# A change to a kernel

A Trainium2 kernel in raw Bass. Each change is traced through the code before it is run; then its result is given, and at the end why.

## The inputs

From the reference program:

~~~python
D_MODEL = 1024
BATCH = 1
SEQ = 256
DEPTH = 2
HEAD_DIM = 64
MIX_WIDTH = D_MODEL
DIFF_WIDTH = MIX_WIDTH // 2
MOBA_WIDTH = MIX_WIDTH - DIFF_WIDTH
DIFF_HEADS = DIFF_WIDTH // (2 * HEAD_DIM)
DIFF_V_DIM = 2 * HEAD_DIM
MOBA_HEADS = MOBA_WIDTH // HEAD_DIM
PROJ_WIDTH = 3 * DIFF_WIDTH + 3 * MOBA_WIDTH
N_BIAS_HEADS = DIFF_HEADS + MOBA_HEADS
D_FF = ((8 * D_MODEL // 3 + 127) // 128) * 128
CONV_WIDTH = 3
DIFF_Q_BLOCK = 128
MOBA_BLOCK = 256
MOBA_TOPK = 3
MOBA_Q_CHUNK = 64
REL_BUCKETS = 32
REL_MAX_EXACT = REL_BUCKETS // 2
REL_MAX_DISTANCE = 1024
NORM_EPS = 1e-6
GRID_W = 64
CTX_LEN = 256
CONV_W = 1024
CONV_K = 3
N_HEADS = 8
N_KV_HEADS = 2
HEAD_DIM_2 = 128
GROUP = N_HEADS // N_KV_HEADS
Q_BLOCK = 128
ROPE_THETA = 10000.0
ROPE_AXIS_DIM = HEAD_DIM_2 // 2
ROPE_PAIRS = ROPE_AXIS_DIM // 2
ATTN_SCALE = HEAD_DIM_2 ** -0.5
GLA_HEADS = 4
GLA_DK = D_MODEL // 2
GLA_DV = D_MODEL
GLA_DKH = GLA_DK // GLA_HEADS
GLA_DVH = GLA_DV // GLA_HEADS
GLA_RANK = 16
def setup_inputs(seed=0):
    out = dict(first_inputs(seed))
    for name, value in second_inputs(seed + 1).items():
        if name != "x":
            out[name + "_2"] = value
    return out
def setup_inputs(seed=0):
    import zlib
    import numpy as np
    out = dict(_drawn_inputs(seed))
    spreads = {}
    factors = {'qk_norm_g': 3.873,
     'diff_subln_g': 4.694,
     'ln_ffn_g': 3.244,
     'conv_b': 3.219,
     'g_post_2': 16.659,
     'q_norm_g_2': 33.803,
     'k_norm_g_2': 30.843,
     'b_decay_fwd_2': 21.482,
     'b_decay_bwd_2': 8.0,
     'gla_norm_g_2': 32.101,
     'b_gate_2': 8.0}
    for name, (base, spread) in spreads.items():
        noise = np.random.default_rng([zlib.crc32(name.encode()), seed]).standard_normal(out[name].shape)
        drawn = base * np.exp(spread * noise) if base else spread * noise
        out[name] = __import__('jax').numpy.asarray(drawn.astype(out[name].dtype))
    for name, factor in factors.items():
        out[name] = (out[name] * factor).astype(out[name].dtype)
    return out
~~~

## The kernel

This version passes the check below. Parts that the changes do not touch are left out, as marked.

~~~python
import concourse.bass as bass
from concourse import mybir
import math
import numpy as np
F32 = mybir.dt.float32
F32R = mybir.dt.float32r
U8 = mybir.dt.uint8
I32 = mybir.dt.int32
ALU = mybir.AluOpType
ACT = mybir.ActivationFunctionType
AX = mybir.AxisListType
ADD, SUB, MUL, MAX, MIN = ALU.add, ALU.subtract, ALU.mult, ALU.max, ALU.min
EPS = 1e-6
BUCKET_STARTS = list(range(17)) + [21, 27, 35, 46, 59, 77, 99, 128, 166, 216]
FF_TILES = 22
PCOLS = {}
_at = 0
for _name, _n in (("ln_attn", 16), ("ln_ffn", 16), ("qkg", 8), ("subg", 2), ("cw", 2 * 3 * 44), ("cb", 88),
                  ("c", 16), ("b_ada", 48), ("g_pre", 16), ("g_post", 16), ("cw2", 48), ("glag", 4),
                  ("b_gate", 48)):
    PCOLS[_name] = _at
    _at += _n
NPAR = _at
MARKS = []
LEVELS = (64, 32, 16, 8, 4, 2, 1)
class Engine:
    def __init__(self, name, sem):
        self.name, self.sem, self.count, self.todo, self.seen, self.n = name, sem, 0, [], {}, 0
    def wait(self, *tokens):
        for t in tokens:
            if t is None:
                continue
            sem, value = t
            key = id(sem)
            if self.seen.get(key, 0) < value:
                self.seen[key] = value
                self.todo.append(lambda e, s=sem, v=value: e.wait_ge(s, v))
    def run(self, fn, after=(), inc=True):
        self.wait(*after)
        self.n += 1
        if inc:
            self.count += 1
            self.todo.append(lambda e, f=fn, s=self.sem: f(e).then_inc(s, 1))
            return (self.sem, self.count)
        self.todo.append(fn)
        return None
    def last(self):
        return (self.sem, self.count) if self.count else None
class Dma:
    def __init__(self, sem):
        self.sem, self.count = sem, 0
    def start(self, eng, out, in_, after=()):
        eng.wait(*after)
        self.count += 16
        eng.todo.append(lambda e, o=out, i=in_, s=self.sem: e.dma_start(o, i).then_inc(s, 16))
        return (self.sem, self.count)
def V(ap, *dims, off=0):
    return bass.AP(ap.tensor, ap.offset + off, [list(ap.ap[0])] + [list(d) for d in dims])
def program(nc, order, A, sems, sb, banks, out):
    PE, AC, DV, PO, SP = (Engine(n, sems[n]) for n in ("pe", "act", "dve", "pool", "sp"))
    used = []
    MARKS.clear()
    def act(o, i, func, after=(), scale=1.0, bias=None, accum=None):
        kw = {}
        if bias is not None:
            kw["bias"] = bias
        if accum is not None:
            kw["accum_out"] = accum
        return AC.run(lambda e: e.activation(o, i, func, scale=scale, **kw), after)
    def tt(E, o, a, b, op, after=()):
        return E.run(lambda e: e.tensor_tensor(o, a, b, op), after)
    def ts(E, o, a, s1, s2, op0, op1, after=()):
        if op1 is None:
            return E.run(lambda e: e.tensor_scalar(o, a, s1, None, op0), after)
        return E.run(lambda e: e.tensor_scalar(o, a, s1, s2, op0, op1), after)
    def stt(o, a, s, b, op0, op1, after=()):
        return DV.run(lambda e: e.scalar_tensor_tensor(out=o, in0=a, scalar=s, in1=b, op0=op0, op1=op1), after)
    def copy(E, o, i, after=()):
        return E.run(lambda e: e.tensor_copy(o, i), after)
    def red(o, i, op, after=(), negate=None):
        return DV.run(lambda e: e.tensor_reduce(out=o, in_=i, axis=AX.X, op=op, negate=negate), after)
    def mm(o, l, r, start, stop, after=(), inc=False):
        PE.n += l.dtype == F32
        return PE.run(lambda e: e.matmul(o, l, r, start=start, stop=stop), after, inc)
    def tp(o, i, ident, after=(), inc=False):
        return PE.run(lambda e: e.transpose(o, i, ident), after, inc)
    def mark(label):
        MARKS.append((label, PE.n))
    def fence():
        return [e.last() for e in (PE, AC, DV, PO)]
    free = [[] for _ in range(8)]
    class Ring:
        def __init__(self, ids):
            self.ids, self.at = ids, 0
        def get(self):
            for _ in self.ids:
                b = self.ids[self.at % len(self.ids)]
                self.at += 1
                if free[b] is not None:
                    toks, free[b] = free[b], None
                    return b, banks[b], toks
            raise AssertionError("every bank of the ring is held")
    def let(b, *toks):
        free[b] = list(toks)
    NR, NS = 5, 4
# ... lines 106 to 111 left out
    def load_upto(n):
        while order is not None and st["load"] <= n and st["load"] < len(order):
            u = st["load"]
            if u >= NR and u - NR not in done_raw:
                return
            name, idx, cols, kind = order[u]
            s = u % NR
            loaded[u] = raw_dma[s].start(SP, sb["RAW"][:, s, 0:cols], A[name][idx, :, 0:cols], raw_free[s])
            st["load"] += 1
    def split_upto(n):
        while order is not None and st["split"] <= n and st["split"] < len(order):
# ... lines 123 to 145 left out
            st["split"] += 1
    def get_w(name, idx, cols=1024, kind="split"):
        used.append((name, idx, cols, kind))
        u = st["get"]
        st["get"] += 1
        if order is None:
            if kind == "raw":
                return sb["RAW"][:, 0, 0:cols], None, []
            return sb["SPH"][:, 0, 0:cols], sb["SPL"][:, 0, 0:cols], []
        assert order[u] == (name, idx, cols, kind)
        split_upto(u + NS + 1)
        hi, lo, s, q, toks = ready[u]
        return hi, lo, toks
    def put_w(tok, back=0):
        if order is None:
            return
        u = st["get"] - 1 - back
        _, _, s, q, _ = ready.pop(u)
        if s is not None:
            raw_free[s] = [tok]
            done_raw.add(u)
        else:
            spl_free[q] = [tok]
            held.discard(q)
    xdma, cdma = Dma(sems["xs"]), Dma(sems["cst"])
    xdma.start(AC, sb["XS"][:, 0, :], A["x"][0, 0:128, :])
    xdma.start(AC, sb["XS"][:, 1, :], A["x"][0, 128:256, :])
    xdma.start(AC, sb["IDENT"][:, :], A["ident"])
    T_x = xdma.start(AC, sb["PAR"][:, :], A["par"])
    for o, i in ((sb["TRI"][:, :], "tri"), (sb["MASKF"][:, :], "mask"), (sb["OH"][0:32, 0:384], "onehot"),
                 (sb["RB"][0:32, 0:12], "rel_bias"), (sb["MROW"][0:12, 0:384], "maskrow"), (sb["LAMR"][:, :], "lamr")):
        cdma.start(PO, o, A[i])
    T_const = cdma.start(PO, sb["XS"][:, 2:4, :], A["ctx"][0, :, :].rearrange("(t p) d -> p t d", p=128))
    IDENT = sb["IDENT"][:, :]
    t_mask = copy(DV, sb["MASK"][:, :], sb["MASKF"][:, :], [T_const])
    t_one = DV.run(lambda e: e.memset(sb["ONE"][:, :], 1.0))
    def par(name, i=0, n=1):
        c = PCOLS[name] + i
        return sb["PAR"][:, c:c + n]
    def rsqrt(dst, ss, inv, n, after=()):
        w = sb["RS"]
        xh, y, t = w[:, 0, 0:n], w[:, 1, 0:n], w[:, 2, 0:n]
        k = ts(DV, xh, ss, inv, EPS, MUL, ADD, after)
        k = ts(DV, t.bitcast(I32), xh.bitcast(I32), 1, None, ALU.logical_shift_right, None, [k])
        k = ts(DV, y.bitcast(I32), t.bitcast(I32), -1.0, float(0x5f3759df), MUL, ADD, [k])
        for i in range(3):
            k = tt(DV, t, y, y, MUL, [k])
            k = stt(t, t, -0.5, xh, MUL, MUL, [k])
            k = stt(dst if i == 2 else y, t, 1.5, y, ADD, MUL, [k])
        return k
    norm_prev = []
    def norm_T(tiles, XN, DG, ring, gain, after, done, split_ss=False):
        nt = len(tiles)
        prev = list(norm_prev)
        ks = []
        for i, t in enumerate(tiles):
            x, acc = sb["XS"][:, t, :], sb["SS"][:, i:i + 1]
            if i % 2 == 0:
                ks.append(act(XN[:, i, :], x, ACT.Square, list(after[i]) + prev, accum=acc))
            else:
                DV.wait(*after[i], *prev)
                ks.append(DV.run(lambda e, o=XN[:, i, :], x=x, acc=acc: e.scalar_tensor_tensor(
                    out=o, in0=x, scalar=1.0, in1=x, op0=MUL, op1=MUL, accum_out=acc)))
        dg = []
        k = rsqrt(sb["SS"][:, 4:4 + nt], sb["SS"][:, 0:nt], 1.0 / 1024, nt, ks + prev)
        for i in range(nt):
            dg.append(ts(DV, DG[:, i, :], IDENT, sb["SS"][:, 4 + i:5 + i], None, MUL, None, [k, T_x]))
        for kt in range(8):
            b, P, fr = ring.get()
            for i, t in enumerate(tiles):
                tk = mm(P[:, i * 128:(i + 1) * 128], sb["XS"][:, t, kt * 128:(kt + 1) * 128], DG[:, i, :],
                        True, True, fr + [dg[i]] + list(after[i]), inc=i == nt - 1)
            done.setdefault(kt, [])
            done[kt] += gain(kt, b, P, tk)
        norm_prev[:] = [tk, DV.last()]
    HH, HL = sb["HTH"], sb["HTL"]
    def group_T(P, col, hi, lo, n0, n1, after, xh=None, xl=None, hdone=None):
        xh, xl = xh or HH, xl or HL
        wh, wl = (a.rearrange("p (k c) -> p k c", k=8) for a in (hi, lo))
        o = P[:, col:col + n1 - n0]
        PE.wait(*after)
        hdone = hdone or {}
        for kt in range(8):
            PE.wait(*hdone.get(kt, ()))
            mm(o, wh[:, kt, :], xh[:, kt, n0:n1], kt == 0, False)
            mm(o, wh[:, kt, :], xl[:, kt, n0:n1], False, False)
            tk = mm(o, wl[:, kt, :], xh[:, kt, n0:n1], False, kt == 7, inc=kt == 7)
        return tk
    def group_N_gen(name, g, tiles, ring, hdone, res, xh=None, xl=None, by_tile=False):
# ... lines 235 to 237 left out
        def part(i, t, u, hi, lo):
            wh, wl = (a.rearrange("p (k c) -> p k c", k=2) for a in (hi, lo))
            P = got[i][1]
            PE.wait(*got[i][2])
            s = slice(t * 128, (t + 1) * 128)
            for j in range(2):
                kt = 2 * u + j
                PE.wait(*hdone.get(kt, ()))
                mm(P[:, :], xh[:, kt, s], wh[:, j, :], kt == 0, False)
                mm(P[:, :], xl[:, kt, s], wh[:, j, :], False, False)
                tk = mm(P[:, :], xh[:, kt, s], wl[:, j, :], False, kt == 7, inc=j == 1)
            return tk
        if by_tile:
# ... lines 251 to 253 left out
            for i, t in enumerate(tiles):
                for u, (hi, lo, wt) in enumerate(us):
                    PE.wait(*wt)
                    tk = part(i, t, u, hi, lo)
                    if i == n - 1:
# ... lines 259 to 262 left out
        for u in range(4):
            hi, lo, wt = get_w(name, g * 4 + u)
            PE.wait(*wt)
            toks = [part(i, t, u, hi, lo) for i, t in enumerate(tiles)]
            put_w(toks[-1])
# ... lines 268 to 270 left out
    def group_N(*a, **k):
        res = []
        drain(group_N_gen(*a, res, **k))
        return res
    def drain(g):
        for _ in g:
            pass
    def weave(main, side, ratio=1):
        live = True
        acc = 0.0
        for _ in main:
            acc += ratio
            while live and acc >= 1:
                acc -= 1
                try:
                    next(side)
                except StopIteration:
                    live = False
        if live:
            drain(side)
    lo4, hi4 = Ring([0, 1, 2, 3]), Ring([4, 5, 6, 7])
    ada_ring = lo4
    all8 = Ring(list(range(8)))
    b, P, fr = hi4.get()
    tk = mm(P[0:12, 0:384], sb["RB"][0:32, 0:12], sb["OH"][0:32, 0:384], True, True, [T_const], inc=True)
    t1 = tt(DV, sb["RROW"][0:12, :], P[0:12, 0:384], sb["MROW"][0:12, 0:384], ADD, [tk, T_const])
    let(b, t1)
    rd = Dma(sems["bias"])
    tr = rd.start(AC, A["rscr"], V(sb["RROW"][0:12, :], [0, 128], [1, 384]), [t1])
    src = A["rscr"]
    BIAS = sb["BIAS"]
    for part in range(3):
        o = 128 if part == 0 else (part - 1) * 128
        t_bias = rd.start(AC, BIAS[:, :, part * 128:(part + 1) * 128],
                          bass.AP(src.tensor, src.offset + 127 + o, [[383, 128], [128 * 384, 12], [1, 128]]), [tr])
    c, cs = par("c", 0, 16), sb["CS"]
    k = act(cs[:, 0, :], c, ACT.Tanh, [T_x], scale=0.5)
    k = stt(cs[:, 1, :], cs[:, 0, :], 1.0, c, ADD, MUL, [k])
    t_cs = ts(DV, cs[:, 1, :], cs[:, 1, :], 0.5, None, MUL, None, [k])
    mod_done = {0: [], 1: []}
    ada = {"n": 0, "sum": [None, None], "turn": None, "free": [[], []]}
    def ada_turn():
        l, g, toks = ada["turn"]
        ada["turn"] = None
        MT = sb["MODT"]
        for s in range(2):
            b, P, fr = ada_ring.get()
            PE.wait(*fr, *toks)
            for j in range(4):
                tk = tp(P[:, j * 128:(j + 1) * 128], sb["ACC"][:, g % 2, s, j * 128:(j + 1) * 128], IDENT, inc=j == 3)
            k = red(V(MT[:, l, 4 * g:4 * g + 1, s], [2, 4]), P[:, :].rearrange("p (a n) -> p a n", a=4), ADD, [tk])
            let(b, k)
        ada["free"][g % 2] = [tk]
        if g == 5:
            k = tt(DV, MT[:, l, :, :], MT[:, l, :, :], V(par("b_ada", l * 24, 24), [1, 24], [0, 2]), ADD, [k])
            k2 = stt(sb["GP"][:, l, :, :], MT[:, l, 8:16, :], 1.0, V(par("g_pre", l * 8, 8), [1, 8], [0, 2]),
                     ADD, MUL, [k])
            mod_done[l] = [k, k2]
    def ada_step():
        if ada["n"] == 48:
            if ada["turn"]:
                ada_turn()
            return
        l, g, u = ada["n"] // 24, ada["n"] % 24 // 4, ada["n"] % 4
        ada["n"] += 1
        w, _, wt = get_w("w_ada", l * 24 + g * 4 + u, kind="raw")
        last = list(ada["sum"])
        for j in range(2):
            for s in range(2):
                kt = 2 * u + j
                a = sb["ACC"][:, g % 2, s, :]
                wj = w[:, j * 512:(j + 1) * 512]
                m = cs[:, 1, kt * 2 + s:kt * 2 + s + 1]
                if kt == 0:
                    last[s] = ts(DV, a, wj, m, None, MUL, None, wt + [t_cs] + ada["free"][g % 2])
                else:
                    last[s] = stt(a, wj, m, a, MUL, ADD, wt + [last[s]])
        ada["sum"] = last
        put_w(last[1])
        if u == 1 and ada["turn"]:
            ada_turn()
        if u == 3:
            ada["turn"] = (l, g, last)
    QKT, VN, YN, QKN = sb["QKT"], sb["VN"], sb["YN"], sb["QKN"]
    x_done = [[T_x], [T_x]]
    for l in range(2):
        lam_init = 0.8 - 0.6 * math.exp(-0.3 * l)
        sm = sb["SM"]
        lr = sb["LAMR"]
        k = []
        for j in range(2):
            a0 = (l * 4 + 2 * j) * 64
            k1 = tt(DV, sb["LT"][:, 0:64], lr[:, a0:a0 + 64], lr[:, a0 + 64:a0 + 128], MUL, [T_const, T_x, DV.last()])
            k2 = red(sm[:, j:j + 1], sb["LT"][:, 0:64], ADD, [k1])
            k.append(act(sm[:, 2 + j:3 + j], sm[:, j:j + 1], ACT.Exp, [k2]))
        k1 = tt(DV, sm[:, 4:5], sm[:, 3:4], sm[:, 2:3], SUB, k)
        t_lam = ts(DV, sm[:, 5:6], sm[:, 4:5], -lam_init, None, ADD, None, [k1])
        ts(DV, sm[:, 6:7], par("qkg", l * 4), 0.125, None, MUL, None, [T_x])
        ts(DV, sm[:, 7:8], par("qkg", l * 4 + 2), 0.125, None, MUL, None)
        t_cols = ts(DV, sm[:, 8:9], par("subg", l), 1.0 - lam_init, None, MUL, None)
        def gain1(name):
            def f(kt, b, P, tk):
                g = par(name, l * 8 + kt)
                a = act(HH[:, kt, 0:256], P[:, 0:256], ACT.Copy, [tk], scale=g)
                d = stt(HL[:, kt, 0:256], P[:, 0:256], g, HH[:, kt, 0:256].bitcast(F32), MUL, SUB, [a])
                let(b, d)
                return [a, d]
            return f
        mark(f"b1.{l} norm")
        hd = {}
        norm_T((0, 1), sb["XN1"], sb["DG1"], all8, gain1("ln_attn"), x_done, hd)
        mark(f"b1.{l} qkv")
        qk_done, v_done = {}, {}
        pend = None
        FQ = fence()
        def qk_finish(sec, kn):
            for half in range(2):
                b, P, fr = all8.get()
                PE.wait(*fr)
                for f in range(2):
                    for t in range(2):
                        ft = half * 2 + f
                        tk = tp(P[:, (f * 2 + t) * 128:(f * 2 + t + 1) * 128],
                                QKN[:, sec % 2, t, ft * 128:(ft + 1) * 128], IDENT, [kn[t]], inc=f == 1 and t == 1)
                base = {0: 0, 1: 4, 3: 8, 4: 12}[sec] + half * 2
                g = {0: sm[:, 6:7], 1: par("qkg", l * 4 + 1), 3: sm[:, 7:8], 4: par("qkg", l * 4 + 3)}[sec]
                o = QKT[:, base:base + 2, :].rearrange("p a b -> p (a b)")
                t = act(o, P[:, :], ACT.Copy, [tk, t_cols] + FQ, scale=g)
                let(b, t)
                qk_done[(sec, half)] = t
        for sec in range(6):
            got = group_N(f"w_in{l}", sec, (0, 1), all8, hd)
            if sec == 1 and ada["turn"]:
                ada_turn()
            if pend is not None:
                qk_finish(*pend)
                pend = None
            if sec in (2, 5):
                for t, (b, P, tk) in enumerate(got):
                    k = act(VN[:, t, (sec == 5) * 512:(sec == 5) * 512 + 512], P[:, :], ACT.Copy, [tk])
                    let(b, k)
                    v_done[(sec, t)] = k
# ... lines 413 to 427 left out
        mark(f"b1.{l} attn")
        R = sb["RR"]
        E3, PT = sb["E3"], sb["PT3"]
        FA = fence()
        e_done, e_free, pt_free = {}, [FA] * 4, [FA] * 2
        y_done = []
        sc_ring, tp_ring, pv_ring = Ring([0, 1, 2]), Ring([3, 4]), Ring([5, 6, 7])
        pv = {}
        def scores(u):
            s, fam = u % 8, u // 8
            half, ft = s % 2, s // 2
            hb = s // 2 if fam == 0 else 4 + s
            b, P, fr = sc_ring.get()
            p0 = half * 64
            q = QKT[p0:p0 + 64, fam * 8 + ft, :]
            kk = QKT[p0:p0 + 64, fam * 8 + 4 + ft, :]
            PE.wait(*fr, qk_done[(fam * 3, ft // 2)], qk_done[(fam * 3 + 1, ft // 2)])
            mm(P[:, 0:128], q[:, 0:128], kk[:, 0:128], True, True)
            tk = mm(P[:, 128:384], q[:, 128:256], kk[:, 0:256], True, True, inc=True)
            e = u % 4
            LG = E3[:, e, :]
            k = tt(DV, LG, P[:, 0:384], BIAS[:, hb, :], ADD, [tk, t_bias] + e_free[e])
            let(b, k)
            ka = red(R[:, 0, 2 * u:2 * u + 1], LG[:, 0:128], MAX, [k], negate=True)
            kb = red(R[:, 0, 2 * u + 1:2 * u + 2], LG[:, 128:384], MAX, [k], negate=True)
            act(LG[:, 0:128], LG[:, 0:128], ACT.Exp, [ka], bias=R[:, 0, 2 * u:2 * u + 1],
                accum=R[:, 1, 2 * u:2 * u + 1])
            ke = act(LG[:, 128:384], LG[:, 128:384], ACT.Exp, [kb], bias=R[:, 0, 2 * u + 1:2 * u + 2],
                     accum=R[:, 1, 2 * u + 1:2 * u + 2])
            ex_done[u] = ke
        def probs(u):
            s, fam = u % 8, u // 8
            half, ft = s % 2, s // 2
            LG = E3[:, u % 4, :]
# ... lines 462 to 480 left out
        def trans(u):
            e = u % 4
            b, P, fr = tp_ring.get()
            PE.wait(*fr, e_done[u])
            for j in range(3):
                tk = tp(P[:, j * 128:(j + 1) * 128], E3[:, e, j * 128:(j + 1) * 128], IDENT, inc=j == 2)
            e_free[e] = [tk]
            w = u % 2
            k = act(PT[:, w, :], P[:, 0:384], ACT.Copy, [tk] + pt_free[w])
            let(b, k)
            pt_done[u] = k
        pt_done, ex_done = {}, {}
        def values(u):
            w = u % 2
            fam = u // 8
            s = u % 8
            if fam == 0:
                h, dv, per = s // 2, 128, 2
                c0 = h * 128
            else:
                h, dv, per = s, 64, 4
                c0 = 512 + h * 64
            i = h % per
            if i == 0:
                pv[fam] = pv_ring.get()
            b, P, fr = pv[fam]
            PE.wait(*fr, pt_done[u], *v_done.values())
            o = P[:, :].rearrange("p (i t d) -> p i t d", i=per, t=2)
            mm(o[:, i, 0, :], PT[:, w, 0:128], VN[:, 0, c0:c0 + dv], True, True)
            mm(o[:, i, 1, :], PT[:, w, 128:256], VN[:, 0, c0:c0 + dv], True, False)
            tk = mm(o[:, i, 1, :], PT[:, w, 256:384], VN[:, 1, c0:c0 + dv], False, True, inc=True)
            pt_free[w] = [tk]
            if i < per - 1:
                return
            cb = c0 - i * dv
            yo = V(YN[:, 0, cb:cb + 1], [dv, per], [1024, 2], [1, dv])
            if fam == 1:
                r0 = 2 * (u - per + 1)
                k = tt(DV, yo, o, V(R[:, 2, r0:r0 + 1], [2, per], [1, 2], [0, dv]), MUL, [tk])
                let(b, k)
                y_done.append(k)
            else:
                k = act(sb["SQ"][:, 0, :], P[:, :], ACT.Square, [tk, DV.last()])
                k = red(sb["QS"][:, 0, 0:4], sb["SQ"][:, 0, :].rearrange("p (g d) -> p g d", d=128), ADD, [k])
                k = rsqrt(sb["QS"][:, 1, 0:4], sb["QS"][:, 0, 0:4], 1.0 / 128, 4, [k])
                k = tt(DV, yo, o, V(sb["QS"][:, 1, 0:1], [2, per], [1, 2], [0, dv]), MUL, [k])
                let(b, k)
                y_done.append(k)
        def attn1():
            us = [u for u in range(16)]
            tr_ = [u for u in us if u >= 8 or u % 2 == 1]
            ev = []
            for u in range(20):
                if u < 16:
                    scores(u)
                if 0 <= u - 1 < 16:
                    probs(u - 1)
                if u - 2 in tr_:
                    trans(u - 2)
                if u - 3 in tr_:
                    values(u - 3)
                yield
        drain(attn1())
        mark(f"b1.{l} wout")
        yd = {}
        for kt2 in range(4):
            b, P, fr = all8.get()
            PE.wait(*fr, *y_done)
            for f in range(2):
# ... lines 550 to 561 left out
        xd = [[], []]
        for g in range(2):
            for t, (b, P, tk) in enumerate(group_N(f"w_out{l}", g, (0, 1), all8, yd, by_tile=g == 1)):
                xs = sb["XS"][:, t, g * 512:(g + 1) * 512]
                k = tt(DV, xs, P[:, :], xs, ADD, [tk])
                let(b, k)
                xd[t].append(k)
        mark(f"b1.{l} norm2")
        hd = {}
        norm_T((0, 1), sb["XN1"], sb["DG1"], all8, gain1("ln_ffn"), xd, hd)
        mark(f"b1.{l} ffn")
        up_ring = Ring([0, 1, 2, 3])
        accs = [(i, banks[i], free[i]) for i in (4, 5, 6, 7)]
        for i in (4, 5, 6, 7):
            free[i] = None
        FF = fence()
        ada["free"] = [FF, FF]
        f_free = [FF, FF]
        a_free = [[], [], []]
        a_done = {}
        def ff_up(j):
            b, P, fr = up_ring.get()
            for side in range(2):
                hi, lo, wt = get_w(f"w_up{l}", side * FF_TILES + j)
                tk = group_T(P, side * 256, hi, lo, 0, 256, fr + wt, hdone=hd)
                put_w(tk)
            i = j % 2
            C = sb["FC"]
            outs = []
            for side in range(2):
                ft = side * FF_TILES + j
                w = [par("cw", (l * 3 + q) * 44 + ft) for q in range(3)]
                c = C[:, i, side, :]
                u = P[:, side * 256:(side + 1) * 256]
                outs.append(act(c, u, ACT.Identity, [tk] + f_free[i], scale=w[2], bias=par("cb", l * 44 + ft)))
            for side in range(2):
                ft = side * FF_TILES + j
                w = [par("cw", (l * 3 + q) * 44 + ft) for q in range(3)]
                c = C[:, i, side, :]
                u = P[:, side * 256:(side + 1) * 256]
                k = stt(c[:, 1:256], u[:, 0:255], w[1], c[:, 1:256], MUL, ADD, [outs[1]])
                k = stt(c[:, 2:256], u[:, 0:254], w[0], c[:, 2:256], MUL, ADD, [k])
                outs[side] = k
            let(b, k)
            th = sb["FT"][:, i, :]
            kt_ = act(th, C[:, i, 0, :], ACT.Tanh, [outs[0]], scale=0.5)
            k = stt(th, th, 1.0, C[:, i, 0, :], ADD, MUL, [kt_])
            k = stt(th, th, 0.5, C[:, i, 1, :], MUL, MUL, [k, outs[1]])
            s = j % 3
            kh = act(sb["AH"][:, s, :], th, ACT.Copy, [k] + a_free[s])
            kl = tt(PO, sb["AL"][:, s, :], th, sb["AH"][:, s, :].bitcast(F32), SUB, [kh] + a_free[s])
            f_free[i] = [k, kh, kl]
            a_done[j] = [kh, kl]
        def ff_down(j):
            hi, lo, wt = get_w(f"w_down{l}", j)
            s = j % 3
            PE.wait(*wt, *a_done[j])
            for t in range(2):
                for g in range(2):
                    b, P, fr = accs[t * 2 + g]
                    PE.wait(*fr)
                    xh, xl = sb["AH"][:, s, t * 128:(t + 1) * 128], sb["AL"][:, s, t * 128:(t + 1) * 128]
                    wh, wl = hi[:, g * 512:(g + 1) * 512], lo[:, g * 512:(g + 1) * 512]
                    mm(P[:, :], xh, wh, j == 0, False)
                    mm(P[:, :], xl, wh, False, False)
                    tk = mm(P[:, :], xh, wl, False, j == FF_TILES - 1, inc=True)
            put_w(tk)
            a_free[s] = [tk]
            return tk
        for j in range(FF_TILES + 2):
            if j < FF_TILES:
                ff_up(j)
            if j >= 2:
                tk = ff_down(j - 2)
            ada_step()
        x_done = [[], []]
        for t in range(2):
            for g in range(2):
                b, P, _ = accs[t * 2 + g]
                xs = sb["XS"][:, t, g * 512:(g + 1) * 512]
                k = tt(DV, xs, P[:, :], xs, ADD, [tk])
                let(b, k)
                x_done[t].append(k)
    mark("ada")
    mark("ada")
    while ada["n"] < 48 or ada["turn"]:
        ada_step()
    mark("b2")
    spill = [Dma(sems["sp0"]), Dma(sems["sp1"])]
    sp_done = [spill[0].start(PO, A["xscr"][0, 0:256, :].rearrange("(t p) d -> p t d", p=128),
                              sb["XS"][:, 0:2, :], x_done[0] + x_done[1])]
    sp_done.append(spill[1].start(PO, A["xscr"][0, 256:512, :].rearrange("(t p) d -> p t d", p=128),
                                  sb["XS"][:, 2:4, :], [T_const]))
    x_done += [[T_const], [T_const]]
    gdma, tdma, wdma, rdma = Dma(sems["gd"]), Dma(sems["td"]), Dma(sems["wd"]), Dma(sems["rdl"])
    odma = Dma(sems["out"])
    MT, GP = sb["MODT"], sb["GP"]
    ASC = 128 ** -0.5
    for l in range(2):
        last = l == 1
        NT = 256 if last else 512
# ... lines 663 to 684 left out
        def gain2(kt, b, P, tk):
            w = sb["HV"][:, kt % 2, :]
            ds = []
            for s in range(2):
                ds.append(ts(DV, w[:, s * 256:(s + 1) * 256], P[:, s * 256:(s + 1) * 256], GP[:, l, kt, s:s + 1],
                             MT[:, l, kt, s:s + 1], MUL, ADD, [tk] + hv_free[kt % 2] + mod_done[l]))
            let(b, ds[1])
            a = act(HH[:, kt, :], w, ACT.Copy, ds)
            d = tt(PO if kt % 2 else DV, HL[:, kt, :], w, HH[:, kt, :].bitcast(F32), SUB, [a])
            hv_free[kt % 2] = [a, d]
            return [a, d]
        hv_free = [[], []]
        hd = {}
# ... lines 698 to 700 left out
        GQ, GK, GV = sb["GQ"], sb["GK"], sb["GV"]
        tiles4 = (0, 1, 2, 3)
        hi, lo, wt = get_w(f"wr{l}", 0, cols=256)
        b, P, fr = all8.get()
        wh, wl = (a.rearrange("p (k c) -> p k c", k=8) for a in (hi, lo))
        PE.wait(*wt, *fr)
        for t in range(4):
            s = slice(t * 128, (t + 1) * 128)
            for kt in range(8):
                PE.wait(*hd[kt])
                o = P[:, t * 32:(t + 1) * 32]
                mm(o, HH[:, kt, s], wh[:, kt, :], kt == 0, False)
# ... lines 713 to 734 left out
        b, P, fr = all8.get()
# ... lines 736 to 745 left out
        def gla(ring):
# ... lines 747 to 749 left out
            for s in (1, 0):
                full = s in streams
                F = fence() + sp_done
# ... lines 753 to 815 left out
                def views(h):
                    nb = 1024 // (2 * h)
                    up = lambda a: V(a, [2 * h, nb], [1, h], off=h)
                    dn = lambda a: V(a, [2 * h, nb], [1, h])
                    per = lambda a, st_, off: V(a, [st_, 4], [2 * h, 128 // h], [1, h], off=off)
                    return nb, up, dn, per
# ... lines 822 to 841 left out
                def scale(j):
# ... lines 843 to 846 left out
                    E, M = sb["EB"][:, i, :, :], sb["MB"][:, i, :, :]
# ... lines 848 to 858 left out
                def product(j):
# ... lines 860 to 863 left out
                    if kind == "cross":
                        b, P, fr = ring.get()
                        PE.wait(*fr, *m_done[j])
                        M = sb["MB"][:, slot[j], :, :]
# ... lines 868 to 872 left out
                    else:
                        for hp in ((d,) if kind == "diag" else range(2)):
                            b, P, fr = ring.get()
                            PE.wait(*fr, *(sdone if kind == "diag" else m_done[j]))
                            for x in range(4):
                                hd_, sl = hp * 2 + x // 2, slice((x % 2) * 128, (x % 2 + 1) * 128)
# ... lines 879 to 985 left out
        AF = sb["AF"]
# ... lines 987 to 989 left out
        ns = 1 if last else 2
        def branch_a(ring):
            for ft in range(8):
                i = ft % 2
# ... lines 994 to 1029 left out
        ABH, ABL = sb["ABH"], sb["ABL"]
        def split_ab(kt, v, after, n=NT):
            a = act(ABH[:, kt, 0:n], v, ACT.Copy, after)
            d = tt(PO if kt % 2 else DV, ABL[:, kt, 0:n], v, ABH[:, kt, 0:n].bitcast(F32), SUB, [a] + list(after))
            return [a, d]
        ab = {}
        def conv_split():
            for kt in range(8):
                ab[kt] = split_ab(kt, AF[:, kt, 0:NT], F2)
                yield
        QT, KT, VV = sb["QT"], sb["KT"], sb["VV"]
# ... lines 1041 to 1100 left out
        if not last:
            jobs += [(1, h, t) for h in range(8) for t in range(2)]
        def attn2(ring):
            AE, AP2, AR = sb["AE"], sb["APT"], sb["AR"]
            drain_gen = q_end
# ... lines 1106 to 1125 left out
            def pb(j):
                s, h, t = jobs[j]
                nk = 512 if s == 0 else 256
                e = a = j % 4
                k = xd2[j]
                k = DV.run(lambda en: en.reciprocal(AR[:, 2, a:a + 1], AR[:, 1, a:a + 1]), [k])
                ed[j] = ts(DV, AE[:, e, 0:nk], AE[:, e, 0:nk], AR[:, 2, a:a + 1], None, MUL, None, [k])
            def tr_(j):
                s, h, t = jobs[j]
                nk = 4 if s == 0 else 2
                b, P, fr = ring.get()
                e, w = j % 4, j % 2
                PE.wait(*fr, ed[j])
                for i in range(nk):
                    tk = tp(P[:, i * 128:(i + 1) * 128], AE[:, e, i * 128:(i + 1) * 128], IDENT, inc=i == nk - 1)
                e_free[e] = [tk]
                k = act(AP2[:, w, 0:nk * 128], P[:, 0:nk * 128], ACT.Copy, [tk] + p_free[w])
                let(b, k)
                pd[j] = k
# ... lines 1145 to 1172 left out
        S = sb["S"]
# ... lines 1174 to 1176 left out
        s_done = {}
        def branch_out(bi, ring, ab):
            for ft in range(8):
                hi, lo, wt = get_w(f"wmg{l}", bi * 8 + ft)
# ... lines 1181 to 1201 left out
        side = attn2(hi4)
        next(side), next(side)
        weave(branch_out(0, lo4, ab), side, 2.6)
        def z_stage(name, value, ring):
            r = {}
            for ft in range(8):
# ... lines 1208 to 1220 left out
        def val_b(ft, z, kz):
            return stt(z, z, 0.5, QT[:, ft, 0:NT], MUL, MUL, [kz] + o_done)
# ... lines 1223 to 1227 left out
        def val_c(ft, z, kz):
            b, P, fr = hi4.get()
            PE.wait(*fr, *og_done)
            nt = NT // 128
            for t in range(nt):
                tk = tp(P[:, t * 128:(t + 1) * 128], GV[:, t, ft * 128:(ft + 1) * 128], IDENT, inc=t == nt - 1)
            k = ts(DV, z, z, 0.5, None, MUL, None, [kz])
            k = stt(z, P[:, 0:NT], par("glag", l * 2 + ft % 2), z, MUL, MUL, [tk, k])
            let(b, k)
            return k
# ... lines 1238 to 1242 left out
        gb = []
        def gate_rows(ring):
            ks = [tt(DV, sb["GC"][:, s, :], MT[:, l, 16:24, s], par("g_post", l * 8, 8), MUL, F5 + mod_done[l])
                  for s in range(ns)]
# ... lines 1247 to 1261 left out
        TRI_ONES = sb["TRI"][:, 128:256]
# ... lines 1263 to 1269 left out
        for kt in range(8):
# ... lines 1271 to 1275 left out
        x_done = []
# ... lines 1277 to 1310 left out
def build(nc, args, out):
    base = 16512
    class Map:
        def __init__(self):
            self.t = {}
        def put(self, name, off, shape, dt=F32):
            n = int(np.prod(shape[1:])) * (1 if dt == U8 else 4)
            h = nc.alloc_sbuf_tensor_at(name, shape, dt, offset=base + off)
            self.t[name] = h
            return -(-(off + n) // 32) * 32
# ... lines 1321 to 1326 left out
    D = o
# ... lines 1328 to 1344 left out
    C = o
# ... lines 1346 to 1367 left out
    Z = a
# ... lines 1369 to 1387 left out
    p = m.put("YN", C + 16384, [128, 2, 1024])
    p = m.put("QKN", p, [128, 2, 2, 512])
    p = m.put("VN", p, [128, 2, 1024])
    qkt_at = p
    p = m.put("QKT", p, [128, 16, 256])
    p = m.put("BIAS", p, [128, 12, 384])
    e3_at = p
    p = m.put("E3", p, [128, 4, 384])
    p = m.put("PT3", p, [128, 2, 384])
    m.put("MASKF", p, [128, 14 * 128])
    p = m.put("XN1", p, [128, 2, 1024])
    p = m.put("DG1", p, [128, 2, 128])
    p = m.put("SQ", p, [128, 2, 512])
    p = m.put("QS", p, [128, 2, 16])
    p = m.put("RR", p, [128, 4, 32])
    p = m.put("SM", p, [128, 16])
    p = m.put("LT", p, [128, 64])
    p = m.put("LAMR", p, [128, 512])
    m.put("ACC", e3_at, [128, 2, 2, 512])
    m.put("FT", m.put("FC", qkt_at, [128, 2, 2, 256]), [128, 2, 256])
    p = m.put("AH", p, [128, 3, 256], F32R)
    p = m.put("AL", p, [128, 3, 256], F32R)
    x1 = m.put("OH", C + 16384, [32, 384])
    x1 = m.put("RB", x1, [32, 12])
    x1 = m.put("MROW", x1, [12, 384])
    x1 = m.put("RROW", x1, [12, 384])
    top = max(p, m.t.pop("end2"))
    print("SBUF top", base + top, "of", nc.sbuf_usable_end)
    print("tops", base + p, base + max(e, zw))
    assert base + top <= nc.sbuf_usable_end
    sb = m.t
    names = ["pe", "act", "dve", "pool", "sp"] + [f"raw{i}" for i in range(5)] + \
        ["cst", "bias",  "xs", "sp0", "sp1", "gd", "td", "wd", "rdl", "out"]
    sems = {n: nc.alloc_semaphore("s_" + n) for n in names}
    banks = [nc.alloc_psum_tensor(f"pb{i}", [128, 512], F32) for i in range(8)]
    order, _ = program(nc, None, args, sems, sb, banks, out)
    _, E = program(nc, order, args, sems, sb, banks, out)
    print({k: len(e.todo) for k, e in E.items()})
    with nc.Block() as block:
        @block.sync
        def _(eng):
            for f in E["sp"].todo:
                f(eng)
        @block.scalar
        def _(eng):
            for f in E["act"].todo:
                f(eng)
        @block.vector
        def _(eng):
            for f in E["dve"].todo:
                f(eng)
        @block.gpsimd
        def _(eng):
            for f in E["pool"].todo:
                f(eng)
        @block.tensor
        def _(eng):
            for f in E["pe"].todo:
                f(eng)
# ... lines 1447 to 1449 left out
    tri = np.concatenate([(s <= t), np.ones((128, 128)), (s >= t)], axis=1).astype(np.float32) / np.float32(16)
# ... lines 1451 to 1455 left out
    mask = np.concatenate(masks, axis=1).astype(np.float32)
    bucket = np.searchsorted(np.array(BUCKET_STARTS), np.arange(256), side="right") - 1
    onehot = np.zeros((32, 384), np.float32)
    for i in range(256):
        onehot[bucket[255 - i], i] = 1.0
    maskrow = np.zeros((12, 384), np.float32)
    maskrow[:, 256:] = -1e30
    pos = np.arange(256)
    fr = (10000.0 ** (-np.arange(32, dtype=np.float32) * 2.0 / 64)).astype(np.float32)
# ... lines 1465 to 1473 left out
    def T(w):
        return np.ascontiguousarray(w.reshape(8, 128, -1, 128).transpose(2, 1, 0, 3)).reshape(-1, 128, 1024)
    def N(w):
        k, c = w.shape
        return np.ascontiguousarray(w.reshape(k // 256, 2, 128, c // 512, 512).transpose(3, 0, 2, 1, 4)).reshape(-1, 128, 1024)
    def cols(a):
        return a.reshape(-1, 128).T
# ... lines 1481 to 1518 left out
def kernel(**inputs):
# ... lines 1520 to 1523 left out
    for name, a in lay_out(inputs).items():
        a = np.ascontiguousarray(a)
        arrays["in_" + name] = a
        args[name] = nc.dram_tensor("in_" + name, a.shape, mybir.dt.from_np(a.dtype), kind="ExternalInput").ap()
    args["rscr"] = nc.dram_tensor("rscr", (12, 128, 384), F32, kind="Internal").ap()
    args["xscr"] = nc.dram_tensor("xscr", (1, 512, 1024), F32, kind="Internal").ap()
    out = nc.dram_tensor("out0", (1, 256, 1024), F32, kind="ExternalOutput").ap()
# ... lines 1531 to 1534 left out
~~~

## The check

Each version is built for the chip and then run in the instruction-level simulator with its race detector on. The run must end, and the outputs must be finite and agree with the reference within bounds. A version can fail by a data race, a semaphore race, a deadlock, NaN or inf, wrong values, a read of memory that it has not written, or a refusal by the build. The simulator fills memory that was never written with NaN and refuses most reads of bytes that still belong to an earlier tile.

## Change 1, to the kernel above

~~~diff
--- before.py
+++ after.py
@@ -172,12 +172,14 @@
     xdma.start(AC, sb["XS"][:, 1, :], A["x"][0, 128:256, :])
     xdma.start(AC, sb["IDENT"][:, :], A["ident"])
     T_x = xdma.start(AC, sb["PAR"][:, :], A["par"])
-    for o, i in ((sb["TRI"][:, :], "tri"), (sb["MASKF"][:, :], "mask"), (sb["OH"][0:32, 0:384], "onehot"),
-                 (sb["RB"][0:32, 0:12], "rel_bias"), (sb["MROW"][0:12, 0:384], "maskrow"), (sb["LAMR"][:, :], "lamr")):
-        cdma.start(PO, o, A[i])
-    T_const = cdma.start(PO, sb["XS"][:, 2:4, :], A["ctx"][0, :, :].rearrange("(t p) d -> p t d", p=128))
+    for o, i in ((sb["OH"][0:32, 0:384], "onehot"), (sb["RB"][0:32, 0:12], "rel_bias"),
+                 (sb["MROW"][0:12, 0:384], "maskrow"), (sb["LAMR"][:, :], "lamr")):
+        T_bias_in = cdma.start(PO, o, A[i])
+    kdma = Dma(sems["cst2"])
+    kdma.start(PO, sb["TRI"][:, :], A["tri"])
+    kdma.start(PO, sb["MASKF"][:, :], A["mask"])
+    T_const = kdma.start(PO, sb["XS"][:, 2:4, :], A["ctx"][0, :, :].rearrange("(t p) d -> p t d", p=128))
     IDENT = sb["IDENT"][:, :]
-    t_mask = copy(DV, sb["MASK"][:, :], sb["MASKF"][:, :], [T_const])
     t_one = DV.run(lambda e: e.memset(sb["ONE"][:, :], 1.0))
     def par(name, i=0, n=1):
         c = PCOLS[name] + i
@@ -194,7 +196,8 @@
             k = stt(dst if i == 2 else y, t, 1.5, y, ADD, MUL, [k])
         return k
     norm_prev = []
-    def norm_T(tiles, XN, DG, ring, gain, after, done, split_ss=False):
+    def norm_T(tiles, XN, DG, ring, gain, after, done, side=(), ahead=0):
+        side = iter(side)
         nt = len(tiles)
         prev = list(norm_prev)
         ks = []
@@ -210,7 +213,10 @@
         k = rsqrt(sb["SS"][:, 4:4 + nt], sb["SS"][:, 0:nt], 1.0 / 1024, nt, ks + prev)
         for i in range(nt):
             dg.append(ts(DV, DG[:, i, :], IDENT, sb["SS"][:, 4 + i:5 + i], None, MUL, None, [k, T_x]))
+        for _ in range(ahead):
+            next(side, None)
         for kt in range(8):
+            next(side, None)
             b, P, fr = ring.get()
             for i, t in enumerate(tiles):
                 tk = mm(P[:, i * 128:(i + 1) * 128], sb["XS"][:, t, kt * 128:(kt + 1) * 128], DG[:, i, :],
@@ -218,6 +224,7 @@
             done.setdefault(kt, [])
             done[kt] += gain(kt, b, P, tk)
         norm_prev[:] = [tk, DV.last()]
+        drain(side)
     HH, HL = sb["HTH"], sb["HTL"]
     def group_T(P, col, hi, lo, n0, n1, after, xh=None, xl=None, hdone=None):
         xh, xl = xh or HH, xl or HL
@@ -289,68 +296,63 @@
         if live:
             drain(side)
     lo4, hi4 = Ring([0, 1, 2, 3]), Ring([4, 5, 6, 7])
-    ada_ring = lo4
+    ada_ring = Ring([7])
+    low7 = Ring([0, 1, 2, 3, 4, 5, 6])
     all8 = Ring(list(range(8)))
-    b, P, fr = hi4.get()
-    tk = mm(P[0:12, 0:384], sb["RB"][0:32, 0:12], sb["OH"][0:32, 0:384], True, True, [T_const], inc=True)
-    t1 = tt(DV, sb["RROW"][0:12, :], P[0:12, 0:384], sb["MROW"][0:12, 0:384], ADD, [tk, T_const])
-    let(b, t1)
-    rd = Dma(sems["bias"])
-    tr = rd.start(AC, A["rscr"], V(sb["RROW"][0:12, :], [0, 128], [1, 384]), [t1])
-    src = A["rscr"]
-    BIAS = sb["BIAS"]
-    for part in range(3):
-        o = 128 if part == 0 else (part - 1) * 128
-        t_bias = rd.start(AC, BIAS[:, :, part * 128:(part + 1) * 128],
-                          bass.AP(src.tensor, src.offset + 127 + o, [[383, 128], [128 * 384, 12], [1, 128]]), [tr])
     c, cs = par("c", 0, 16), sb["CS"]
     k = act(cs[:, 0, :], c, ACT.Tanh, [T_x], scale=0.5)
     k = stt(cs[:, 1, :], cs[:, 0, :], 1.0, c, ADD, MUL, [k])
     t_cs = ts(DV, cs[:, 1, :], cs[:, 1, :], 0.5, None, MUL, None, [k])
     mod_done = {0: [], 1: []}
-    ada = {"n": 0, "sum": [None, None], "turn": None, "free": [[], []]}
-    def ada_turn():
-        l, g, toks = ada["turn"]
-        ada["turn"] = None
+    def ada_steps():
         MT = sb["MODT"]
-        for s in range(2):
-            b, P, fr = ada_ring.get()
-            PE.wait(*fr, *toks)
-            for j in range(4):
-                tk = tp(P[:, j * 128:(j + 1) * 128], sb["ACC"][:, g % 2, s, j * 128:(j + 1) * 128], IDENT, inc=j == 3)
-            k = red(V(MT[:, l, 4 * g:4 * g + 1, s], [2, 4]), P[:, :].rearrange("p (a n) -> p a n", a=4), ADD, [tk])
-            let(b, k)
-        ada["free"][g % 2] = [tk]
-        if g == 5:
-            k = tt(DV, MT[:, l, :, :], MT[:, l, :, :], V(par("b_ada", l * 24, 24), [1, 24], [0, 2]), ADD, [k])
-            k2 = stt(sb["GP"][:, l, :, :], MT[:, l, 8:16, :], 1.0, V(par("g_pre", l * 8, 8), [1, 8], [0, 2]),
-                     ADD, MUL, [k])
-            mod_done[l] = [k, k2]
-    def ada_step():
-        if ada["n"] == 48:
-            if ada["turn"]:
-                ada_turn()
-            return
-        l, g, u = ada["n"] // 24, ada["n"] % 24 // 4, ada["n"] % 4
-        ada["n"] += 1
-        w, _, wt = get_w("w_ada", l * 24 + g * 4 + u, kind="raw")
-        last = list(ada["sum"])
-        for j in range(2):
-            for s in range(2):
-                kt = 2 * u + j
-                a = sb["ACC"][:, g % 2, s, :]
-                wj = w[:, j * 512:(j + 1) * 512]
-                m = cs[:, 1, kt * 2 + s:kt * 2 + s + 1]
-                if kt == 0:
-                    last[s] = ts(DV, a, wj, m, None, MUL, None, wt + [t_cs] + ada["free"][g % 2])
-                else:
-                    last[s] = stt(a, wj, m, a, MUL, ADD, wt + [last[s]])
-        ada["sum"] = last
-        put_w(last[1])
-        if u == 1 and ada["turn"]:
-            ada_turn()
-        if u == 3:
-            ada["turn"] = (l, g, last)
+        for l in range(2):
+            for g in range(6):
+                b, P, fr = ada_ring.get()
+                for u in range(4):
+                    w, _, wt = get_w("w_ada", l * 24 + g * 4 + u, kind="raw")
+                    PE.wait(t_cs, *fr, *wt)
+                    for j in range(2):
+                        kt = 2 * u + j
+                        tk = mm(P[0:2, :], cs[:, 1, kt * 2:kt * 2 + 2], w[:, j * 512:(j + 1) * 512], kt == 0, kt == 7,
+                                inc=j == 1)
+                    put_w(tk)
+                    if u < 3:
+                        yield False
+                k = act(sb["AROW"][0:2, :], P[0:2, :], ACT.Copy, [tk, PE.last()])
+                yield False
+                for j in range(4):
+                    tk = tp(P[:, 2 * j:2 * j + 2], sb["AROW"][0:2, j * 128:(j + 1) * 128], IDENT[0:2, 0:2], [k],
+                            inc=j == 3)
+                k = tt(DV, MT[:, l, 4 * g:4 * g + 4, :], P[:, 0:8].rearrange("p (j s) -> p j s", j=4),
+                       V(par("b_ada", l * 24 + 4 * g, 4), [1, 4], [0, 2]), ADD, [tk])
+                let(b, k)
+                if g == 5:
+                    k2 = stt(sb["GP"][:, l, :, :], MT[:, l, 8:16, :], 1.0, V(par("g_pre", l * 8, 8), [1, 8], [0, 2]),
+                             ADD, MUL, [k])
+                    mod_done[l] = [k, k2]
+                yield True
+    ada = ada_steps()
+    def fill_ada(groups):
+        for _ in range(groups):
+            for end in ada:
+                yield
+                if end:
+                    break
+    BIAS = sb["BIAS"]
+    def bias_strips():
+        b, P, fr = hi4.get()
+        tk = mm(P[0:12, 0:384], sb["RB"][0:32, 0:12], sb["OH"][0:32, 0:384], True, True, [T_bias_in], inc=True)
+        t1 = tt(DV, sb["RROW"][0:12, :], P[0:12, 0:384], sb["MROW"][0:12, 0:384], ADD, [tk, T_bias_in])
+        let(b, t1)
+        rd = Dma(sems["bias"])
+        tr = rd.start(PO, A["rscr"], V(sb["RROW"][0:12, :], [0, 128], [1, 384]), [t1])
+        src = A["rscr"]
+        for part in range(3):
+            o = 128 if part == 0 else (part - 1) * 128
+            t_bias = rd.start(PO, BIAS[:, :, part * 128:(part + 1) * 128],
+                              bass.AP(src.tensor, src.offset + 127 + o, [[383, 128], [128 * 384, 12], [1, 128]]), [tr])
+        return t_bias
     QKT, VN, YN, QKN = sb["QKT"], sb["VN"], sb["YN"], sb["QKN"]
     x_done = [[T_x], [T_x]]
     for l in range(2):
@@ -360,7 +362,7 @@
         k = []
         for j in range(2):
             a0 = (l * 4 + 2 * j) * 64
-            k1 = tt(DV, sb["LT"][:, 0:64], lr[:, a0:a0 + 64], lr[:, a0 + 64:a0 + 128], MUL, [T_const, T_x, DV.last()])
+            k1 = tt(DV, sb["LT"][:, 0:64], lr[:, a0:a0 + 64], lr[:, a0 + 64:a0 + 128], MUL, [T_bias_in, T_x, DV.last()])
             k2 = red(sm[:, j:j + 1], sb["LT"][:, 0:64], ADD, [k1])
             k.append(act(sm[:, 2 + j:3 + j], sm[:, j:j + 1], ACT.Exp, [k2]))
         k1 = tt(DV, sm[:, 4:5], sm[:, 3:4], sm[:, 2:3], SUB, k)
@@ -378,7 +380,11 @@
             return f
         mark(f"b1.{l} norm")
         hd = {}
-        norm_T((0, 1), sb["XN1"], sb["DG1"], all8, gain1("ln_attn"), x_done, hd)
+        norm_T((0, 1), sb["XN1"], sb["DG1"], low7, gain1("ln_attn"), x_done, hd,
+               fill_ada(2), 5)
+        if l == 0:
+            t_bias = bias_strips()
+            t_mask = copy(DV, sb["MASK"][:, :], sb["MASKF"][:, :], [T_const])
         mark(f"b1.{l} qkv")
         qk_done, v_done = {}, {}
         pend = None
@@ -400,8 +406,6 @@
                 qk_done[(sec, half)] = t
         for sec in range(6):
             got = group_N(f"w_in{l}", sec, (0, 1), all8, hd)
-            if sec == 1 and ada["turn"]:
-                ada_turn()
             if pend is not None:
                 qk_finish(*pend)
                 pend = None
@@ -431,7 +435,7 @@
         FA = fence()
         e_done, e_free, pt_free = {}, [FA] * 4, [FA] * 2
         y_done = []
-        sc_ring, tp_ring, pv_ring = Ring([0, 1, 2]), Ring([3, 4]), Ring([5, 6, 7])
+        sc_ring, tp_ring, pv_ring = Ring([0, 1, 2]), Ring([3, 4]), Ring([5, 6])
         pv = {}
         def scores(u):
             s, fam = u % 8, u // 8
@@ -540,7 +544,7 @@
                 if u - 3 in tr_:
                     values(u - 3)
                 yield
-        drain(attn1())
+        weave(attn1(), fill_ada(3), 0.8)
         mark(f"b1.{l} wout")
         yd = {}
         for kt2 in range(4):
@@ -568,14 +572,13 @@
                 xd[t].append(k)
         mark(f"b1.{l} norm2")
         hd = {}
-        norm_T((0, 1), sb["XN1"], sb["DG1"], all8, gain1("ln_ffn"), xd, hd)
+        norm_T((0, 1), sb["XN1"], sb["DG1"], low7, gain1("ln_ffn"), xd, hd, fill_ada(1), 2)
         mark(f"b1.{l} ffn")
         up_ring = Ring([0, 1, 2, 3])
         accs = [(i, banks[i], free[i]) for i in (4, 5, 6, 7)]
         for i in (4, 5, 6, 7):
             free[i] = None
         FF = fence()
-        ada["free"] = [FF, FF]
         f_free = [FF, FF]
         a_free = [[], [], []]
         a_done = {}
@@ -633,7 +636,6 @@
                 ff_up(j)
             if j >= 2:
                 tk = ff_down(j - 2)
-            ada_step()
         x_done = [[], []]
         for t in range(2):
             for g in range(2):
@@ -644,8 +646,7 @@
                 x_done[t].append(k)
     mark("ada")
     mark("ada")
-    while ada["n"] < 48 or ada["turn"]:
-        ada_step()
+    drain(ada)
     mark("b2")
     spill = [Dma(sems["sp0"]), Dma(sems["sp1"])]
     sp_done = [spill[0].start(PO, A["xscr"][0, 0:256, :].rearrange("(t p) d -> p t d", p=128),
@@ -1391,19 +1392,18 @@
     qkt_at = p
     p = m.put("QKT", p, [128, 16, 256])
     p = m.put("BIAS", p, [128, 12, 384])
-    e3_at = p
+    m.put("MASKF", p, [128, 14 * 128])
     p = m.put("E3", p, [128, 4, 384])
     p = m.put("PT3", p, [128, 2, 384])
-    m.put("MASKF", p, [128, 14 * 128])
     p = m.put("XN1", p, [128, 2, 1024])
     p = m.put("DG1", p, [128, 2, 128])
     p = m.put("SQ", p, [128, 2, 512])
+    p = m.put("AROW", p, [2, 512])
     p = m.put("QS", p, [128, 2, 16])
     p = m.put("RR", p, [128, 4, 32])
     p = m.put("SM", p, [128, 16])
     p = m.put("LT", p, [128, 64])
     p = m.put("LAMR", p, [128, 512])
-    m.put("ACC", e3_at, [128, 2, 2, 512])
     m.put("FT", m.put("FC", qkt_at, [128, 2, 2, 256]), [128, 2, 256])
     p = m.put("AH", p, [128, 3, 256], F32R)
     p = m.put("AL", p, [128, 3, 256], F32R)
@@ -1417,7 +1417,7 @@
     assert base + top <= nc.sbuf_usable_end
     sb = m.t
     names = ["pe", "act", "dve", "pool", "sp"] + [f"raw{i}" for i in range(5)] + \
-        ["cst", "bias",  "xs", "sp0", "sp1", "gd", "td", "wd", "rdl", "out"]
+        ["cst", "cst2", "bias",  "xs", "sp0", "sp1", "gd", "td", "wd", "rdl", "out"]
     sems = {n: nc.alloc_semaphore("s_" + n) for n in names}
     banks = [nc.alloc_psum_tensor(f"pb{i}", [128, 512], F32) for i in range(8)]
     order, _ = program(nc, None, args, sems, sb, banks, out)
~~~

### Trace

1. The diff, hunk by hunk.
 - Constant DMAs: four stay on `cst` (`T_bias_in`); TRI, MASKF and ctx move to a new `cst2` (`T_const`). `t_mask` moves.
 - `norm_T`: `split_ss` is replaced by `side`, `ahead`; the side generator is advanced and drained.
 - `ada_ring` becomes bank 7; `low7` is banks 0-6. The DVE modulation sums and ACC become PE matmuls through AROW. The bias code becomes `bias_strips()`, with its DMAs on Pool.
 - LAMR waits on `T_bias_in`.
 - The b1 norms use `low7` with `fill_ada(2)` or `fill_ada(1)`; attention is woven with `fill_ada(3)`; `pv_ring` is `[5, 6]`.
 - FFN and tail: `ada_step` and `ada["free"]` go, and `drain(ada)` comes.
 - Layout: MASKF moves onto E3, AROW is added, ACC is removed, one semaphore is added.

2. DMA semaphores. `cdma` starts four DMAs, so `T_bias_in` is (cst, 64), the full total. `kdma` starts three, so `T_const` is (cst2, 48), also the total. No wait asks for part of a count while a later DMA on that semaphore is in flight. In `bias_strips`, `tr` is 16, and each later start carries `[tr]`, so nothing else is in flight when 16 is awaited; `t_bias` is 64, again full. This respects the Trainium skill's warning that two DMAs in flight can fill an intermediate count.

3. Who lost a wait on `T_const`? Before, PE waited for it at the bias matmul; now PE waits only `T_bias_in`, which covers RB and OH. TRI and XS tiles 2, 3 are read in block 2. DVE waits `T_const` at `t_mask`; `FQ = fence()` comes after that and holds `DV.last()`; `qk_finish` puts FQ on the ACT copy into QKT; `scores` makes PE wait on `qk_done`. PE is therefore ordered after `T_const` transitively. The spill and `x_done` name it as well. LAMR, MROW and the RROW add wait on `T_bias_in` directly.

4. MASKF on E3 and PT3. It has 14*128*4 = 7168 bytes; E3 has 4*384*4 = 6144 and PT3 3072, together 9216. It covers E3 and 1024 bytes of PT3. Can something write E3 before `t_mask` reads MASKF? ACC is gone. The first E3 write is in `scores` on DVE, which waits on a PE token that follows `qk_done`, hence FQ, hence `t_mask`. PT3 is written by ACT behind FA and later tokens. The old overlap was with XN1; that overlap is gone.

5. OH, RB, MROW and RROW lie at `C + 16384`, over YN: 1536+48 (rounded to 64)+1536+1536 is below 8192, so QKN is untouched. They are now read after the first norm. YN is first written in `values` by DVE. DVE has by then waited `t_bias` in `scores`, which is behind `tr`, the read of RROW. PE's reads of OH and RB are behind `tk`, awaited by the RROW add. Closed.

6. Generator counts. A group yields False after u = 0, 1, 2, False after the copy, then True: five. `fill_ada(2)` has 10 yields; the norm offers 5 + 8 = 13 and then drains. `fill_ada(1)` has 5 against 2 + 8. In attention, 20 trips at 0.8 give about 16 for 15, and `weave` drains what is left. A `break` out of `for end in ada` does not close the generator, since the name `ada` still holds it. Groups per layer: 2+3+1 = 6; two layers give the 12 of the loops. The final `drain(ada)` only ends it.

7. Bank 7. It is taken at the start of a group and let before `yield True`. During the norms other work uses banks 0-6; in attention 0-2, 3-4, 5-6. Could qkv or wout meet bank 7 held? Each filler is drained first, so it is free, and `accs` takes a real token list from `free[7]`. After the FFN, `let(b, k)` returns it, so layer 1 starts with that token in `fr`. `pv_ring` with two banks: family 0 takes a bank at heads 0 and 2, family 1 at 0 and 4, each released before the next is taken. One is held at a time.

8. One ada group on PE. `mm(P[0:2, :], cs[:, 1, kt*2:kt*2+2], w[...], kt == 0, kt == 7)`: stationary [128,2], moving [128,512], output [2,512] floats, one full bank. No other matmul writes bank 7 between the yields, so `first_mm` elsewhere cannot clear its bits. `cs` is covered by `t_cs`, `w` by `wt`. The last `tk` increments at u = 3, j = 1. ACT copies to AROW after `tk`.

9. AROW reuse: the next group's copy waits for a matmul token later in PE order than the previous transposes; the skill has matmuls complete in program order. Transposes wait on `k`, so they neither overwrite bank 7 during ACT's read nor read AROW early. In: [2,128], identity [2,2], out [128,2] at columns 2j. DVE adds after the last transpose's `tk`. The next group's PE work waits `fr` = that add. ACT, PE and DVE thus take turns on the bank.

10. Values. P[p, 2j+s] holds row s, column j*128+p; the add writes MT[:, l, 4g+j, s] with bias column l*24+4g+j. The old code gave the same indices: `MT[:, l, 4*g, s]` stepped by 2 over j, column kt*2+s of `cs` as the multiplier. GP at g = 5 reads MT 8:16 from groups 2 and 3; waiting on group 5's `k` on the in-order DVE covers those. `mod_done` is set in both layers before b2.

11. Weight stream. In an ada step `get_w` and `put_w` are adjacent, with no other `get_w` inside norm or attention loops, so `back=0` names the right entry. `load_upto` needs u-5 in `done_raw`; at a raw u, entries through u+4 can load. `raw_free` becomes a PE token, which SP waits on. The body of `split_upto` is partly left out; runs of up to twelve raw entries occupy no split slot by `put_w`. Every wait names a token already emitted, so no cycle can arise across engines.

12. Pool-issued bias DMAs: the RROW one has 12*128 runs, the strips 128*12 each, about 1536 descriptors, plain fp32 with no transpose, legal from Pool. Sources and destinations stay in HBM and SBUF.

13. Space. AROW adds 2048 bytes to the chain ending in AL; C and `end2` are left out, so the total cannot be formed. `split_ss` is dropped; the block-2 call to `norm_T` lies in lines 698-700, left out, and the parameter was unused in the printed body. AROW in block 2 lies under later buffers only behind fences, which cover PE and ACT.

14. Weighing. No printed line shows an unordered access, a held bank, or a wrong index. The riskiest new access is the shared bank 7 with AROW, closed by `[tk, PE.last()]`, `[k]` and `let(b, k)`; next MASKF under E3, closed by FQ. What remains is the unprinted space total and the split bookkeeping. The forecast is a pass.

Verdict before the run: it passes the check (chance of passing: 85 in 100).

### Result

The version failed with a data race.

~~~text
PsumBankConflict: PSUM bank conflict (core 0): Activation READ(pb4) and the earlier PE WRITE(pb4) both use PSUM bank 4, partitions 0-31, and nothing orders them: the earlier instruction is PE instruction #41 and engine Activation is only synchronized with PE instructions through #34.
Prior Instruction I-11274 :  PE Matmult wait:S[s_cst]>=64 out=[dt.float32@pb4_set:[[512, 12], [1, 384]]] in=[dt.float32@OH_130_set:[[384, 32], [1, 384]], dt.float32@RB_131_set:[[12, 32], [1, 12]]] start_tensor_calc=True stop_tensor_calc=True tile_size=(32, 32) tile_position=(0, 0)  update:S[s_pe]++1
Current Instruction I-1650 : ACT Activation wait:S[s_pe]>=15 out=[dt.float32r@HTH_52_set+2048:[[4096, 128], [1, 256]]] in=[dt.float32@pb4_set:[[512, 128], [1, 256]], 0, dt.float32@PAR_55_set+4:[[590, 128], [1, 1]], 0] func=ActivationFunctionType.Copy  update:S[s_act]++1
~~~

## Trying a fix

The ACT copy reads `pb4` after `s_pe>=15`. Two PE increments come per norm trip after five from `ahead`, so 15 is the norm matmul of `kt` 4, which `low7` puts in bank 4; `HTH+2048` is `kt` 4 as well. The PE matmul on `OH` and `RB`, PE #41, waits only for `s_cst>=64`. In `bias_strips`, `hi4.get()` also returns bank 4 with its release tokens in `fr`, but the `mm` never waits on `fr`. The change set this off by moving the bias matmul behind the first norm; before, `fr` was empty. PE must wait for the `gain1` DVE token `d`, itself behind the ACT read. Adding `fr` supplies it and holds for any bank; the other printed PE users of rings already wait on theirs.

~~~diff
--- before.py
+++ after.py
@@ -343,5 +343,5 @@
     def bias_strips():
         b, P, fr = hi4.get()
-        tk = mm(P[0:12, 0:384], sb["RB"][0:32, 0:12], sb["OH"][0:32, 0:384], True, True, [T_bias_in], inc=True)
+        tk = mm(P[0:12, 0:384], sb["RB"][0:32, 0:12], sb["OH"][0:32, 0:384], True, True, fr + [T_bias_in], inc=True)
         t1 = tt(DV, sb["RROW"][0:12, :], P[0:12, 0:384], sb["MROW"][0:12, 0:384], ADD, [tk, T_bias_in])
         let(b, t1)
~~~

`fr` holds the token `d` of `kt` 4, which waits for the ACT copy, so both readers of bank 4 finish before the bias matmul writes it. The token is already emitted, so no cycle arises, and no count or space changes. The next user of bank 4 waits on `t1`, behind this matmul. The remaining risk is a later fault that the first one hid, in attention with bank 7 or in left-out lines on weight splitting and buffer placement. Chance of passing: 88 in 100.

The patched version passed the check.

The run confirms the missing wait on `fr`; the patched version was not run on a chip. The patch cures the fault, keeps the whole change, and gives up only the overlap of the bias matmul with the last reads of bank 4. "Two PE increments come per norm trip" holds for `kt` 0 to 4; the two groups of `fill_ada(2)` are then used up, and later trips add one. The count of 15 stands. The printed lines show no other place to mend.

## Why change 1 failed

A PE write and an ACT read of one PSUM bank and quadrant must be ordered, by the message and the Trainium skill's PSUM page. Before the change, the bias matmul ran ahead of every other use of a bank.

A chip could be harmed: for accesses that overlap in time that page reports `PSUM_COLLISION` and wrong read data, and the matmul may overwrite partitions 0-11 before they are read (not run).

The trace in hindsight. No step checked bank 4. Steps 3 and 5 came closest: they visited the bias matmul for `T_bias_in`, RB, OH and RROW, without asking who last used the PSUM bank. Step 7 followed bank 7 and the attention rings only. Step 14's "No printed line shows an unordered access" is therefore false. So are its ranking of bank 7 with AROW as the riskiest new access and its claim that only the space total and the split bookkeeping remained open.

The printed code showed it: `free` is shared by all rings, and `low7 = Ring([0, 1, 2, 3, 4, 5, 6])` overlaps `hi4 = Ring([4, 5, 6, 7])`.

The counts in steps 4, 5 and 6 hold on recount: 7168 bytes for MASKF, 4672 bytes for the four small tensors, five yields per group. The trace named no second fault, and the patched version passed with one wait list changed.

To carry over. When PSUM code moves from the start of a program to a later place, check that the release tokens its ring returns reach the first write's wait list, and find who last read that bank.
